# A change to a kernel

A Trainium2 kernel in Tile. Each change is traced through the code before it is run; then its result is given, and at the end why.

## The inputs

From the reference program:

~~~python
D_MODEL = 1024
BATCH = 1
SEQ = 256
DEPTH = 2
ATTN_HEADS = 8
ATTN_KV_HEADS = 2
ATTN_HEAD_DIM = D_MODEL // ATTN_HEADS
ATTN_WIDTH = ATTN_HEADS * ATTN_HEAD_DIM
ATTN_KV_WIDTH = ATTN_KV_HEADS * ATTN_HEAD_DIM
ATTN_ROT_DIM = ATTN_HEAD_DIM // 4
IDX_HEADS = 8
IDX_DIM = 64
IDX_ROT_DIM = IDX_DIM // 4
INDEX_TOPK = 256
Q_BLOCK = 128
ROPE_THETA = 500000.0
GDN_HEADS = 8
GDN_DK = 128
GDN_DV = 128
GDN_QK_WIDTH = GDN_HEADS * GDN_DK
GDN_WIDTH = GDN_HEADS * GDN_DV
GDN_QKV_WIDTH = 2 * GDN_QK_WIDTH + GDN_WIDTH
CONV_K = 4
CHUNK = 64
N_BRANCH = 2
NORM_EPS = 1e-6
IN_SPLITS = [
    ATTN_WIDTH,
    ATTN_KV_WIDTH,
    ATTN_KV_WIDTH,
    ATTN_WIDTH,
    IDX_HEADS * IDX_DIM,
    IDX_DIM,
    IDX_HEADS,
    GDN_QKV_WIDTH,
    GDN_WIDTH,
    GDN_HEADS,
    GDN_HEADS,
    N_BRANCH * D_MODEL,
]
IN_COLS = sum(IN_SPLITS)
IN_SPLIT_IDX = [sum(IN_SPLITS[:i + 1]) for i in range(len(IN_SPLITS) - 1)]
N_MIXERS = 4
HEADS_PER_GROUP = 4
NSA_HEADS = HEADS_PER_GROUP
def setup_inputs(seed=0):
    out = dict(first_inputs(seed))
    for name, value in second_inputs(seed + 1).items():
        if name != "x":
            out[name + "_2"] = value
    return out
def setup_inputs(seed=0):
    import zlib
    import numpy as np
    out = dict(_drawn_inputs(seed))
    spreads = {}
    factors = {'gdn_norm_gain': 2.714,
     'nsa_qk_gain_2': 4.113,
     'diff_qk_gain_2': 3.167,
     'gla_norm_2': 3.37,
     'hgrn_norm_2': 3.337,
     'ple_norm_2': 38.636,
     'diff_lambda_2': 4.219,
     'diff_norm_2': 5.619,
     'norm_ffn_2': 3.002}
    for name, (base, spread) in spreads.items():
        noise = np.random.default_rng([zlib.crc32(name.encode()), seed]).standard_normal(out[name].shape)
        drawn = base * np.exp(spread * noise) if base else spread * noise
        out[name] = __import__('jax').numpy.asarray(drawn.astype(out[name].dtype))
    for name, factor in factors.items():
        out[name] = (out[name] * factor).astype(out[name].dtype)
    return out
~~~

## The kernel

This version passes the check below. Parts that the changes do not touch are left out, as marked.

~~~python
import itertools
import math
from contextlib import ExitStack
import numpy as np
import concourse.bass as bass
import concourse.tile as tile
from concourse import mybir
F32 = mybir.dt.float32
F32R = mybir.dt.float32r
BF = mybir.dt.bfloat16
I32 = mybir.dt.int32
U32 = mybir.dt.uint32
# ... lines 13 to 15 left out
PSUM = bass.MemoryType.PSUM
T, D, P = 256, 1024, 128
KD = D // P
EPS = 1e-6
# ... lines 20 to 41 left out
        at = 0
        for nm, v in parts:
# ... lines 44 to 52 left out
def staggered(items, stages, lag=1):
    n = len(items)
    st = [None] * n
    for i in range(n + lag):
        if i < n:
            st[i] = stages[0](*items[i])
        if i >= lag:
            r = st[i - lag]
            for f in stages[1:]:
                r = f(r, *items[i - lag])
def interleave(*gens):
    gens = list(gens)
    while gens:
        for g in list(gens):
            if next(g, gens) is gens:
                gens.remove(g)
def halves(n):
    return [slice(i * 512, (i + 1) * 512) for i in range(n // 512)]
def load_w(k, srcs, ncol, kb=KD, name="raw"):
    k.nraw += 1
    pools = [k.wraw] * 4 + [k.wraw2] * k.nraw2 if k.nraw2 else [k.wraw]
    raw = pools[k.nraw % len(pools)].tile([P, kb, ncol], F32, tag="raw", name=name)
    c = 0
    for src in srcs if isinstance(srcs, (list, tuple)) else [srcs]:
        n = src.shape[1]
        k.nc.sync.dma_start(raw[:, :, c : c + n], src.rearrange("(k p) c -> p k c", p=P))
        c += n
    return raw
def split(k, raw_view, shape, tag="w"):
# ... lines 82 to 94 stand in the diff
    nc.tensor.matmul(out, lh, rl, start=False, stop=False)
    nc.tensor.matmul(out, ll, rh, start=False, stop=stop)
def chunks(k, src, ncol, nk=KD, kload=4, ksub=2):
    for k0 in range(0, nk, kload):
        rows = slice(k0 * P, (k0 + kload) * P)
        raw = load_w(k, [q[rows] for q in src] if isinstance(src, list) else src[rows], ncol, kload)
        for k1 in range(0, kload, ksub):
            yield k0 + k1, split(k, raw[:, k1 : k1 + ksub, :], [P, ksub, ncol])
def ahead(k, src, ncol):
    g = chunks(k, src, ncol)
    return itertools.chain([next(g), next(g)], g)
def proj_tok(k, src, ncol, hl, evac, kload=4, ksub=2, pre=None):
    nc = k.nc
    hi, lo = hl
    nk = hi.shape[1]
    ps = [k.pmm.tile([P, 512], F32, tag="mm", name=f"pt{tt}")[:, :ncol] for tt in range(2)]
    def go(tt, k0, w):
        sl = slice(tt * P, (tt + 1) * P)
        for j in range(ksub):
            kk = k0 + j
            mm3(nc, ps[tt], hi[:, kk, sl], lo[:, kk, sl], w[0][:, j, :], w[1][:, j, :], kk == 0, kk == nk - 1)
    prev = None
    for c in pre or chunks(k, src, ncol, nk, kload, ksub):
        go(0, *c)
        if prev:
            go(1, *prev)
        prev = c
    evac(0, ps[0])
    go(1, *prev)
    evac(1, ps[1])
# ... lines 125 to 131 stand in the diff
        n = min(lw, ncol - l0)
        raw = load_w(k, src[:, l0 : l0 + n], n)
        ps = k.pmm.tile([P, 512], F32, tag="mm", name="pc")
        done = []
        for c0 in range(0, n, P):
            w = min(P, n - c0)
            wh, wl = split(k, raw[:, :, c0 : c0 + w], [P, KD, w])
            o = ps[:w, 2 * c0 : 2 * c0 + 256]
            mm_ch(nc, o, wh, wl, hi, lo)
# ... lines 141 to 146 stand in the diff
def new_ss(k):
    k.ss = k.nrm.tile([P, 2, 2], F32, tag="ss", name="ss")
def sumsq(k, ss, tt, j, x, junk):
    k.nc.scalar.activation(junk, x, AF.Square, scale=D**-0.5, accum_out=ss[:, tt, j : j + 1])
def rms(k, ss, tt):
    ms = k.nrm.tile([P, 1], F32, tag="ms", name="nms")
    k.nc.vector.scalar_tensor_tensor(ms, ss[:, tt, 0:1], ss[:, tt, 1:2], k.eps, op0=ALU.add, op1=ALU.add)
    r = k.nrm.tile([P, 1], F32, tag="nr", name="nr", bufs=4)
    powm(k, r, ms, -0.5)
    return r
def next_gain(k):
    if k.gains:
        k.gain = k.nrm.tile([P, D], F32, tag="gain", name="gain", bufs=1)
        k.nc.sync.dma_start(k.gain, k.gains.pop(0).partition_broadcast(P))
def tile_T(k, hl, src, tt, qs=(0, 1)):
    nc = k.nc
    hi, lo = hl
    sl = slice(tt * P, (tt + 1) * P)
    for q in qs:
        pool, tag, bufs = ((k.pmm, "mm", None), (k.pmx, "gd", 2))[tt]
        pt = pool.tile([P, 512], F32, tag=tag, bufs=bufs, name="ptr").rearrange("p (a b) -> p a b", a=4)
# ... lines 168 to 177 left out
    hl = new_T(k)
    if xn is None:
        xn = k.wraw.tile([P, 2, D], F32, tag="raw", name="xn")
    for tt in range(2):
# ... lines 182 to 189 left out
    hl = new_T(k)
    xn = k.wraw.tile([P, 2, D], F32, tag="raw", name="xn")
    r1s = []
    for tt in range(2):
# ... lines 194 to 207 left out
        for tt in range(2):
# ... lines 209 to 225 left out
    for tt in range(2):
# ... lines 227 to 232 left out
    k.ident = k.c["ident"]
# ... lines 234 to 242 left out
    for tt in range(2):
# ... lines 244 to 250 left out
    pt = k.pmm.tile([P, 512], F32, tag="mm", name="pkt")[:, :96]
# ... lines 252 to 255 left out
def setup_rest(k, a):
    nc = k.nc
    k.identb = k.nrm.tile([P, P], BF, name="identb", bufs=1)
    nc.vector.tensor_copy(k.identb, k.ident)
    k.ntrib = k.nrm.tile([P, P], BF, name="ntrib", bufs=1)
    nc.vector.tensor_copy(k.ntrib, k.c["ntri"])
def bcast(k, name, src, n, q=None):
# ... lines 263 to 265 left out
def rope_setup(k, a):
    nc = k.nc
    cp = k.const
    with k.tc.tile_pool(name="rope", bufs=1) as sp:
# ... lines 270 to 274 left out
        for tt in range(2):
# ... lines 276 to 279 left out
        nl = sp.tile([P, 2, 24], F32, name="nl")
# ... lines 281 to 288 left out
        for _ in range(3):
# ... lines 290 to 306 left out
        nc.scalar.activation(k.cos, ab, AF.Sin, scale=-1.0, bias=hp)
# ... lines 308 to 321 left out
def block1_layer(k, a, l, hl, pre):
# ... lines 323 to 325 left out
    sm, big, un, one = k.b1pools
    if True:
        def bigt(name):
            return big.tile([P, 2048], F32, tag="big", name=name)
        def pst(name):
            return k.pmx.tile([P, 512], F32, tag="mx", bufs=3, name=name)
# ... lines 332 to 336 left out
            qi = sm.tile([P, 512], F32, tag="w2", name="qi", bufs=2)
# ... lines 338 to 343 left out
        proj_tok(k, None, 512, hl, ev_qi, pre=pre)
# ... lines 345 to 360 left out
        def ev_kic(b, ps):
            kt = sm.tile([P, T], F32, tag="w1", name="kic", bufs=6)[:72]
# ... lines 363 to 369 left out
        kc = bigt("kc").rearrange("p (h t) -> p h t", h=8)
        qc = bigt("qc").rearrange("p (h t) -> p h t", h=8)
        vt = bigt("vt").rearrange("p (t h d) -> p t h d", t=2, h=8)
        kds = bigt("kds").rearrange("p (a h d) -> p a h d", a=2, h=8)
        kd, St = kds[:, 0], kds[:, 1]
        rss = {n: pst("rss" + n)[:, :16].rearrange("p (t h) -> p t h", t=2) for n in "kq"}
        vsc = one.tile([P, 16], F32, name="vsc")
        bk = one.tile([P, 16], F32, name="bk")
        cq = one.tile([P, 16], F32, name="cq")
        def conv(cb, ps):
            col = lambda i: pk[:, i * 24 + cb : i * 24 + cb + 1]
            acc = sm.tile([P, T], F32, tag="w1", name="acc", bufs=6)
            nc.scalar.activation(acc, ps, AF.Copy, scale=col(3))
# ... lines 383 to 385 left out
            th = sm.tile([P, T], F32, tag="w1", name="th", bufs=6)
            nc.scalar.activation(th, acc, AF.Tanh, scale=0.5)
            return acc, th
        def silu2(out, acc, th):
            nc.vector.scalar_tensor_tensor(out, th, 1.0, acc, op0=ALU.add, op1=ALU.mult)
        def ev_qk(kind, dst):
            def ev(cb, ps):
                h = cb
                acc, th = conv(cb + (8 if kind == "k" else 0), ps)
                silu2(dst[:, h, :], acc, th)
                sq = sm.tile([P, T], F32, tag="w1", name="sq", bufs=6)
                nc.gpsimd.tensor_tensor(sq, dst[:, h, :], dst[:, h, :], op=ALU.mult)
                for tt in range(2):
# ... lines 399 to 408 stand in the diff
        powm(k, vsc, vsc, 0.5)
        wba = one.tile([P, KD, 16], F32, name="wba")
        nc.sync.dma_start(wba, w[:, 7240:7256].rearrange("(k p) c -> p k c", p=P))
        bah = one.tile([P, KD, 16], F32R, name="bah")
        bal = one.tile([P, KD, 16], F32R, name="bal")
        nc.scalar.copy(bah, wba)
        nc.vector.tensor_sub(bal, wba, bah)
        bp = pst("bap")
        mm_ch(nc, bp[:16, :T], bah, bal, hl[0], hl[1])
        bs = sm.tile([P, 512], F32, tag="w2", name="bas", bufs=2)[:16, :T]
        nc.scalar.copy(bs, bp[:16, :T])
        ba = pst("ba")[:, :32].rearrange("p (t n) -> p t n", t=2)
        for tt in range(2):
            nc.tensor.transpose(ba[:, tt, :], bs[:, tt * P : (tt + 1) * P], k.ident[:16, :16])
        S8 = [P, 2, 8]
        bt = one.tile(S8, F32, name="bt")
        nc.scalar.activation(bt, ba[:, :, 0:8], AF.Tanh, scale=0.5)
        nc.vector.tensor_scalar(bt, bt, 1.0, None, op0=ALU.add)
        y = one.tile(S8, F32, name="y")
        nc.vector.tensor_tensor(y, ba[:, :, 8:16], k.dtb[l][:, None, :].to_broadcast(S8), op=ALU.add)
        e = one.tile(S8, F32, name="e")
        nc.vector.scalar_tensor_tensor(e, y, -1.0, y, op0=ALU.mult, op1=ALU.max)
        nc.scalar.activation(e, e, AF.Exp, scale=-1.0)
# ... lines 432 to 445 left out
        nc.scalar.activation(k.alog[l], k.alog[l], AF.Exp)
        g = one.tile(S8, F32, name="g")
        nc.vector.scalar_tensor_tensor(g, y, -1.0, k.alog[l][:, None, :].to_broadcast(S8),
                                       op0=ALU.mult, op1=ALU.mult)
        gp = pst("gp")[:, :24]
        nc.tensor.matmul(gp[:, 0:16], c["triu"], g.rearrange("p t h -> p (t h)"), start=True, stop=True)
        nc.tensor.matmul(gp[:, 16:24], c["sl"], g[:, 0, :], start=True, stop=True)
        gc = one.tile([P, 24], F32, name="gc")
        nc.vector.tensor_copy(gc, gp)
        egc = one.tile([P, 8], F32, name="egc")
        nc.scalar.activation(egc, gc[:, 8:16], AF.Exp)
        kdec = one.tile([P, 8], F32, name="kdec")
        nc.scalar.activation(kdec, gc[:, 16:24], AF.Exp)
        nc.vector.tensor_scalar(bk, sk, 4 * EPS, None, op0=ALU.add)
# ... lines 460 to 476 stand in the diff
        def units():
            U = []
            for hg in range(2):
                u = K()
                u.hg, u.hs = hg, range(hg * 4, hg * 4 + 4)
                U.append(u)
            return U
        def inverse(tt, U):
            sl = slice(tt * P, (tt + 1) * P)
            col = lambda t_, hh: t_[:, tt * 8 + hh : tt * 8 + hh + 1]
            for u in U:
                gr = v4(gdt("gr"))
                u.d = un.tile(bc, F32, tag="d", name="d", bufs=4)
                for h, hh in enumerate(u.hs):
                    nc.tensor.matmul(gr[:, h, :], g[:, tt, hh : hh + 1].to_broadcast([P, P]), c["triu"],
                                     start=True, stop=True)
                for h, hh in enumerate(u.hs):
                    nc.vector.tensor_scalar(u.d[:, h, :], gr[:, h, :], col(gc, hh), 0.0,
                                            op0=ALU.subtract, op1=ALU.min)
                nc.scalar.activation(u.d, u.d, AF.Exp)
                nc.gpsimd.tensor_tensor(u.d, u.d, c["triu"][:, None, :].to_broadcast(bc), op=ALU.mult)
            yield
            for u in U:
                kkp = v4(gdt("kk"))
                u.at = un.tile(bc, F32, tag="at", name="at")
# ... lines 502 to 535 left out
            for s in (8, 16):
                ev = lambda ap: ap.rearrange("p h (b two s) -> p h b two s", two=2, s=s)
# ... lines 538 to 565 left out
            for s in (32, 64):
                prs = [(slice(b, b + s), slice(b + s, b + 2 * s)) for b in range(0, P, 2 * s)]
# ... lines 568 to 595 left out
        def outputs(tt, U):
            sl = slice(tt * P, (tt + 1) * P)
# ... lines 598 to 630 left out
            for u in U:
# ... lines 632 to 634 left out
                for h, hh in enumerate(u.hs):
                    nc.scalar.activation(ob[:, tt, hh, :], op[:, h, :], AF.Copy, scale=col(cq, hh))
            yield
            for u in U:
                if tt == 1:
                    qs = v4(gdt("qs"))
                    ec = sm.tile([P, 4], F32, tag="ec", name="ec")
                    nc.vector.tensor_mul(ec, egc[:, u.hg * 4 : u.hg * 4 + 4], cq[:, 8 + u.hg * 4 : 12 + u.hg * 4])
                    for h, hh in enumerate(u.hs):
                        nc.tensor.matmul(qs[:, h, :], qc[:, hh, sl], St[:, hh, :], start=True, stop=True)
                    for h, hh in enumerate(u.hs):
                        nc.vector.scalar_tensor_tensor(ob[:, 1, hh, :], qs[:, h, :], ec[:, h : h + 1],
                                                       ob[:, 1, hh, :], op0=ALU.mult, op1=ALU.add)
            yield
        U = [units(), units()]
        interleave(inverse(0, U[0]))
        def ev_v(cb, ps):
            acc, th = conv(cb + 16, ps)
            silu2(th, acc, th)
            pt = pst("vtp")
            for tt in range(2):
                nc.tensor.transpose(pt[:, tt * P : (tt + 1) * P], th[:, tt * P : (tt + 1) * P], k.ident)
# ... lines 657 to 664 stand in the diff
        for tt in range(2):
            S = P * (tt + 1)
            isc = one.tile([P, S], F32, name=f"isc{tt}")
            for hp in range(4):
                pe = pst("ie")
                po = pst("io")
                for j, ps in ((0, pe), (1, po)):
                    rows = slice(64 * j, 64 * j + 64)
                    nc.tensor.matmul(ps[:, :S], qiT[rows, hp, tt * P : (tt + 1) * P], kiT[rows, :S],
                                     start=True, stop=True)
                    r = sm.tile([P, T], F32, tag="w1", name="ir", bufs=6)
                    nc.scalar.activation(r[:, :S], ps[:, :S], AF.Relu)
                    h = 2 * hp + j
                    if h == 0:
                        nc.vector.tensor_scalar(isc, r[:, :S], wi[:, tt, h : h + 1], None, op0=ALU.mult)
                    else:
                        nc.vector.scalar_tensor_tensor(isc, r[:, :S], wi[:, tt, h : h + 1], isc,
                                                       op0=ALU.mult, op1=ALU.add)
            nc.vector.tensor_add(isc[:, S - P :], isc[:, S - P :], c["ntri38"])
            m8 = sm.tile([P, 8], F32, tag="m8", name="m8")
            for _ in range(8):
# ... lines 686 to 697 left out
        def ev_qa(hg):
            def ev(tt, ps):
                qt = sm.tile([P, 512], F32, tag="w2", name="qa", bufs=2)
                nc.scalar.copy(qt, ps)
                rope(k, nc.gpsimd, sm, qt, 4, P, 16, tt, 0)
                pt = pst("qat")
                for m in range(4):
                    nc.tensor.transpose(pt[:, m * P : (m + 1) * P], qt[:, m * P : (m + 1) * P], k.ident)
                nc.scalar.copy(qaT[:, hg * 4 : hg * 4 + 4, tt * P : (tt + 1) * P],
                               pt.rearrange("p (m t) -> p m t", m=4))
            return ev
        def ev_kv(tt, ps):
            qt = sm.tile([P, 512], F32, tag="w2", name="ka", bufs=2)
# ... lines 711 to 718 left out
        for hg in range(2):
            proj_tok(k, w[:, hg * 512 : (hg + 1) * 512], 512, hl, ev_qa(hg))
        oa = bigt("oa").rearrange("p (t h d) -> p t h d", t=2, h=8)
        sc = P**-0.5
        def at_a(tt, hp):
            S = P * (tt + 1)
            lp = pst("lg").rearrange("p (h s) -> p h s", h=2)
# ... lines 726 to 730 left out
            mx = sm.tile([P, 2], F32, tag="mx", name="mx", bufs=3)
            nc.vector.tensor_reduce(mx, lp[:, :, :S], axis=AX.X, op=ALU.max)
            nc.vector.tensor_scalar(mx, mx, -sc, None, op0=ALU.mult)
            su = sm.tile([P, 2], F32, tag="su", name="su", bufs=3)
            pr = sm.tile([P, 2, T], F32, tag="p2", name="pr", bufs=3)
            for j in range(2):
                nc.scalar.activation(pr[:, j, :S], lp[:, j, :S], AF.Exp, scale=sc, bias=mx[:, j : j + 1],
                                     accum_out=su[:, j : j + 1])
            nc.vector.reciprocal(su, su)
            return pr, su
        def at_b(r, tt, hp):
            pr, su = r
            pt = pst("prt").rearrange("p (h s t) -> p h s t", h=2, s=2)
            for j in range(2):
                for st in range(tt + 1):
                    nc.tensor.transpose(pt[:, j, st, :], pr[:, j, st * P : (st + 1) * P], k.ident)
            prT = sm.tile([P, 2, 2, P], F32, tag="p2", name="prT", bufs=3)
            nc.scalar.copy(prT[:, :, : tt + 1, :], pt[:, :, : tt + 1, :])
            return prT, su
        def at_c(r, tt, hp):
            prT, su = r
            po = pst("pv")[:, :256].rearrange("p (h d) -> p h d", h=2)
            for j in range(2):
                for st in range(tt + 1):
                    nc.tensor.matmul(po[:, j, :], prT[:, j, st, :], va[:, st, hp // 2, :],
                                     start=st == 0, stop=st == tt)
            for j in range(2):
                nc.vector.tensor_scalar(oa[:, tt, 2 * hp + j, :], po[:, j, :], su[:, j : j + 1], 0.25,
# ... lines 759 to 793 stand in the diff
            fg = bigt("fg")[:, :D]
            nc.sync.dma_start(fg, a["final_gain"].partition_broadcast(P))
        ml = new_T(k)
        wo = a["w_out"][l]
        pre = ahead(k, wo[:, :512], 512)
        for hg in range(2):
            hs = slice(hg * 4, hg * 4 + 4)
            js = slice(hg * 512, (hg + 1) * 512)
            for tt in range(2):
                o4 = ob[:, tt, hs]
# ... lines 804 to 807 left out
                nc.vector.tensor_tensor(o4, o4, G[1][:, tt, js].rearrange("p (h d) -> p h d", h=4), op=ALU.mult)
                nc.vector.tensor_scalar(ss, ss, 16.0 / P, 16 * EPS, op0=ALU.mult, op1=ALU.add)
                powm(k, ss, ss, -0.5)
                for h in range(4):
                    fh = oa[:, tt, hg * 4 + h]
                    nc.vector.scalar_tensor_tensor(fh, o4[:, h], ss[:, h : h + 1], fh, op0=ALU.mult, op1=ALU.add)
                tile_T(k, ml, oaf[:, tt], tt, (hg,))
# ... lines 815 to 818 left out
        def ev_o(j):
            def ev(tt, ps):
                js = slice(j * 512, (j + 1) * 512)
                o = k.x[:, tt, js]
                if l == 0:
                    nc.vector.tensor_add(o, xr[:, tt, js], ps)
                    sumsq(k, ss1, tt, j, o, ps)
                else:
                    r = xr[:, tt, js]
                    nc.vector.tensor_add(r, r, ps)
                    sumsq(k, ss1, tt, j, r, ps)
                    nc.vector.tensor_mul(o, r, fg[:, js])
                    sumsq(k, k.ss, tt, j, o, ps)
# ... lines 832 to 846 left out
    k.dtb, k.alog, k.ikg, k.gng = [], [], [], []
# ... lines 848 to 853 left out
def open_pools(k, es, raw_bufs=4, spl_bufs=3):
# ... lines 855 to 857 left out
    k.pmx = es.enter_context(tc.tile_pool(name="pmx", bufs=2, space=PSUM))
# ... lines 859 to 861 left out
    k.nrm = es.enter_context(tc.tile_pool(name="nrm", bufs=2))
# ... lines 863 to 865 left out
O_NSA, O_DIFF, O_GLA, O_HG = 0, 256, 512, 768
# ... lines 867 to 879 left out
        r.nsa = bcast(k, f"nsag{l}", a["nsa_qk_gain_2"][l].rearrange("g d -> (g d)"), 256)
        r.on = cp.tile([P, 3, 64], F32, name=f"on{l}")
        for j, nm in enumerate(("diff_norm_2", "gla_norm_2", "hgrn_norm_2")):
# ... lines 883 to 891 left out
def prepare_b2(k):
    nc = k.nc
    cp = k.const
    pt = k.pmm.tile([P, 512], F32, tag="mm", name="pct")[:, :70]
# ... lines 896 to 899 left out
    mx = cp.tile([P, 2], F32, name="lbm")
# ... lines 901 to 915 left out
    for l, r in enumerate(k.r2):
# ... lines 917 to 919 left out
        pr = cp.tile([P, 2, 32], F32, name=f"lamp{l}")
        nc.vector.tensor_tensor(pr, lv[:, :, 0, :], lv[:, :, 1, :], op=ALU.mult)
        s2 = cp.tile([P, 2], F32, name=f"lams{l}")
        nc.vector.tensor_reduce(s2, pr, axis=AX.X, op=ALU.add)
# ... lines 924 to 935 left out
def block2_mixers(k, a, l, hl, pre):
# ... lines 937 to 941 left out
    with ExitStack() as es:
        sm = es.enter_context(tc.tile_pool(name=f"b2s{l}", bufs=2))
        one = es.enter_context(tc.tile_pool(name=f"b2o{l}", bufs=1))
        def pst(name):
            return k.pmx.tile([P, 512], F32, tag="mx", bufs=3, name=name)
        def gdt(name):
            return k.pmx.tile([P, 512], F32, tag="gd", name=name)
        def w2(name):
            return sm.tile([P, 512], F32, tag="w2", name=name, bufs=3)
        def n2(name):
            return sm.tile([P, 512], F32, tag="n2", name=name, bufs=6)
        mix = one.tile([P, 2, D], F32, name="mix")
        dT = one.tile([P, 4, T], F32, name="dT")
# ... lines 955 to 973 left out
        proj_tok(k, None, 512, hl, ev_dqk, pre=pre)
# ... lines 975 to 979 left out
        nsa = one.tile([P, 2, 652], F32, name="nsa")
# ... lines 981 to 989 left out
        for tt in range(2):
# ... lines 991 to 999 left out
        qT = one.tile([P, 2, T], F32, name="nqT")
        kTs = one.tile([P, T], F32, name="nkTs")
        kTw = one.tile([P, T], F32, name="nkTw")
        for tt in range(2):
            gain = lambda i: r2.nsa[:, 64 * i : 64 * i + 64]
            qn = n2("qn").rearrange("p (g d) -> p g d", d=64)
            for g in range(6):
                src = [0, 64, 128, 192, 384, 512][g]
# ... lines 1008 to 1016 left out
            sl = slice(tt * P, (tt + 1) * P)
# ... lines 1018 to 1023 left out
        g3 = gates.rearrange("p t (h g) -> p t h g", g=3)
        def compressed():
# ... lines 1026 to 1049 left out
            for j in range(2):
# ... lines 1051 to 1054 left out
                th = n2("cth")[:15, :256]
# ... lines 1056 to 1104 left out
            for tt in range(2):
                nc.vector.tensor_tensor(pc_[:, tt], pc_[:, tt], cmx[:, tt, :, None].to_broadcast([P, 4, 16]),
                                        op=ALU.subtract)
            nc.scalar.activation(pc_, pc_, AF.Exp, scale=0.125)
            yield
            nc.vector.tensor_reduce(cmx, pc_[:, :, :, 0:15], axis=AX.X, op=ALU.add)
            nc.vector.reciprocal(cmx, cmx)
            nc.vector.tensor_tensor(cmx, cmx, g3[:, :, :, 0], op=ALU.mult)
            for tt in range(2):
                nc.vector.tensor_tensor(pc_[:, tt], pc_[:, tt], cok[:, tt : tt + 1, :].to_broadcast([P, 4, 16]),
                                        op=ALU.mult)
                nc.vector.tensor_tensor(pc_[:, tt], pc_[:, tt], cmx[:, tt, :, None].to_broadcast([P, 4, 16]),
                                        op=ALU.mult)
            pt = gdt("pct")
            for tt in range(2):
                nc.tensor.transpose(pt[:64, tt * P : (tt + 1) * P], pc_[:, tt].rearrange("p h n -> p (h n)"), k.ident)
            pcT = sm.tile([64, T], F32, tag="pcT", name="pcT")
            nc.scalar.copy(pcT, pt[:64, :T])
            yield
            oc = gdt("oc")
            for tt in range(2):
                nc.tensor.matmul(oc[:, tt * 256 : (tt + 1) * 256], pcT[:, tt * P : (tt + 1) * P],
                                 vbd.rearrange("p h d -> p (h d)"), start=True, stop=True)
# ... lines 1128 to 1199 stand in the diff
            e0, s0 = r
            prT = transposed(e0, tt, "dpt")
            po = pst("dpo")[:, :128].rearrange("p (n d) -> p n d", n=2)
            for n in range(2):
                h = 2 * n + par
                for st in range(tt + 1):
                    nc.tensor.matmul(po[:, n, :], prT[:, n, st, :], dv[:, st, 64 * h : 64 * h + 64],
                                     start=st == 0, stop=st == tt)
            for n in range(2):
                h = 2 * n + par
                nc.vector.tensor_scalar(mix[:, tt, O_DIFF + 64 * h : O_DIFF + 64 * h + 64], po[:, n, :],
                                        s0[:, n : n + 1], None, op0=ALU.mult)
            if par == 1:
                mv = mix[:, tt, O_DIFF : O_DIFF + 256].rearrange("p (g d) -> p g d", d=64)
                sq = n2("dsq")[:, :256].rearrange("p (g d) -> p g d", d=64)
# ... lines 1215 to 1217 left out
                nc.vector.tensor_scalar(ss, ss, 1.0 / 64, EPS, op0=ALU.mult, op1=ALU.add)
                powm(k, ss, ss, -0.5)
# ... lines 1220 to 1225 left out
        tc.cur_priority = first + 3000
# ... lines 1227 to 1243 left out
        def ev_rq(b, ps):
            if b >= 2:
                return ev_rf(b, ps)
            for j in range(2):
                rows = slice(64 * j, 64 * j + 64)
                nc.scalar.copy(k.qbh[rows, b, j, :], ps[rows])
        def ev_gqk(b, ps):
# ... lines 1251 to 1253 left out
            for j in range(4):
                rows = slice(32 * j, 32 * j + 32)
# ... lines 1256 to 1261 left out
        pt = k.pmm.tile([P, 512], F32, tag="mm", name="glt")
        for tt in range(2):
# ... lines 1264 to 1274 left out
        nc.scalar.activation(ya, ya, AF.Exp, scale=-1.0)
        nc.scalar.activation(ya, ya, AF.Ln, bias=1.0)
# ... lines 1277 to 1279 left out
        last, tc.cur_priority = tc.cur_priority, first
        for _ in comp:
            pass
        first, tc.cur_priority = tc.cur_priority, last
# ... lines 1284 to 1289 left out
        for h in range(4):
            rows = slice(32 * h, 32 * h + 32)
            nc.gpsimd.tensor_tensor(pgk[rows, 0, :], k.qbg[rows, h, :], kcat[rows, 0, :], op=ALU.mult)
        for cb in range(2):
            for j in range(2):
                rows = slice(64 * j, 64 * j + 64)
# ... lines 1296 to 1298 left out
        for tt in range(2):
            sl = slice(tt * P, (tt + 1) * P)
# ... lines 1301 to 1307 left out
        for s in LEVELS:
# ... lines 1309 to 1335 left out
            for tt in range(2):
                sl = slice(tt * P, (tt + 1) * P)
                hs = slice(tt * 64, (tt + 1) * 64)
# ... lines 1339 to 1356 left out
        nc.scalar.activation(E, E, AF.Exp)
# ... lines 1358 to 1361 left out
        nc.vector.tensor_tensor(Qg, k.qbg[:, :, P:], E[:, 0:1, P:].to_broadcast([P, 4, P]), op=ALU.mult)
        for cb in range(2):
            nc.gpsimd.tensor_tensor(Qh[:, cb], k.qbh[:, cb, :, P:], E[:, 1 + cb : 2 + cb, P:].to_broadcast([P, 2, P]),
# ... lines 1365 to 1367 left out
        nc.tensor.matmul(pg, Kt[:, 0, :P], Qg, start=True, stop=True)
        for cb in range(2):
            nc.tensor.matmul(ph[:, 2 * cb : 2 * cb + 2], Kt[:, 1 + cb, :P], Qh[:, cb], start=True, stop=True)
        nc.scalar.copy(AX_[:, 0:4, :], pg)
        nc.scalar.copy(AX_[:, 4:8, :], ph)
        last, tc.cur_priority = tc.cur_priority, first
        def map_a(kind, tt, m):
            return (nsa_a, diff_a)[kind](kind, tt, m)
        def map_b(r, kind, tt, m):
            return (nsa_b, diff_b)[kind](r, kind, tt, m)
        staggered([(kind, tt, m) for tt in range(2) for m in range(2) for kind in (1, 0)], [map_a, map_b])
        tc.cur_priority = last
        def silu2(out, ps, n):
            th = w2("sth")[:, :n]
            nc.scalar.activation(th, ps, AF.Tanh, scale=0.5)
            nc.vector.scalar_tensor_tensor(out, th, 1.0, ps, op0=ALU.add, op1=ALU.mult)
        def ev_rio(tt, ps):
            nc.scalar.copy(vv[:, tt, 1, :], ps[:, :256])
            silu2(og[:, tt, 1, :], ps[:, 256:], 256)
        proj_tok(k, w[:, 1948:2204], 256, hl, lambda tt, ps: silu2(og[:, tt, 0, :], ps, 256), kload=8, ksub=4)
        proj_tok(k, w[:, 2716:3228], 512, hl, ev_rio)
# ... lines 1389 to 1392 left out
        for tt in range(2):
            po = gdt("gpo").rearrange("p (h d) -> p h d", h=8)
            for h in range(8):
                v = lambda st: vv[:, st, h // 4, 64 * (h % 4) : 64 * (h % 4) + 64]
                if tt == 1:
                    nc.tensor.matmul(po[:, h, :], AX_[:, h, :], v(0), start=True, stop=False)
                nc.tensor.matmul(po[:, h, :], k.AT[:, tt, h, :], v(tt), start=tt == 0, stop=True)
            for h in range(8):
                nc.vector.scalar_tensor_tensor(mix[:, tt, O_GLA + 64 * h : O_GLA + 64 * h + 64],
                                               vv[:, tt, h // 4, 64 * (h % 4) : 64 * (h % 4) + 64],
                                               dg[:, tt, h : h + 1], po[:, h, :], op0=ALU.mult, op1=ALU.add)
# ... lines 1404 to 1419 left out
        def ev_o(j):
            def ev(tt, ps):
                o = k.x[:, tt, j * 512 : (j + 1) * 512]
                nc.vector.tensor_add(o, o, ps)
                sumsq(k, k.ss, tt, j, o, ps)
# ... lines 1425 to 1428 left out
def ple_setup(k, a, l, pool, sm):
    pp = pool.tile([P, 2, D], F32, name=f"ple_pp{l}")
    nc = k.nc
    pr = sm.tile([P, 2, 256], F32, tag="h", name="ple_p")
    nc.sync.dma_start(pr, a["p_2"][l, 0].rearrange("(t p) d -> p t d", p=P))
    ph = sm.tile([P, 2, T], F32R, tag="hh", name="ple_h", bufs=3)
    pl = sm.tile([P, 2, T], F32R, tag="hl", name="ple_l", bufs=3)
    pt = k.pmm.tile([P, 512], F32, tag="mm", name="plet").rearrange("p (a b) -> p a b", a=2)
    for j in range(2):
        for tt in range(2):
# ... lines 1439 to 1441 left out
    def ev(j):
        return lambda tt, ps: nc.scalar.activation(pp[:, tt, j * 512 : (j + 1) * 512], ps, AF.Copy, scale=0.5)
# ... lines 1444 to 1448 left out
def ple(k, a, l, pp, sm, pre):
    nc = k.nc
    wg = a["ple_w_gate_2"][l]
    hl = norm_T(k)
    if l == 0:
        new_ss(k)
    def ev(j):
        def f(tt, ps):
            th = sm.tile([P, 512], F32, tag="pth", name="pth")
            nc.scalar.activation(th, ps, AF.Tanh, scale=0.5)
            sl = slice(j * 512, (j + 1) * 512)
            nc.vector.scalar_tensor_tensor(th, th, 1.0, pp[:, tt, sl], op0=ALU.add, op1=ALU.mult)
            o = k.x[:, tt, sl]
            nc.vector.tensor_add(o, o, th)
            if l == 0:
                sumsq(k, k.ss, tt, j, o, ps)
            else:
                nc.sync.dma_start(a["out"][0, tt * P : (tt + 1) * P, sl], o)
        return f
    for j in range(2):
        proj_tok(k, wg[:, j * 512 : (j + 1) * 512], 512, hl, ev(j), pre=None if j else pre)
def ffn_dense(k, a, l):
    nc, tc = k.nc, k.tc
    with tc.tile_pool(name="ff", bufs=2) as sm, tc.tile_pool(name="ff1", bufs=1) as one:
        pp = ple_setup(k, a, l, one, sm)
        wg, wu, wd = a["ffn_w_gate_2"][0], a["ffn_w_up_2"][0], a["ffn_w_down_2"][0]
        def down(fb, hh, hl_, dw):
            dh, dl = split(k, dw, [P, D])
# ... lines 1477 to 1482 left out
        for f0 in range(0, F, 256):
            rg = load_w(k, wg[:, f0 : f0 + 256], 256)
            ru = load_w(k, wu[:, f0 : f0 + 256], 256)
            if f0 == 0:
                pre = [split(k, r[:, :, :P], [P, KD, P]) for r in (rg, ru)]
                hi, lo = norm_T(k)
                acc = [[k.pmx.tile([P, 512], F32, tag=("mx", "gd")[tt], bufs=(3, 2)[tt], name=f"fa{tt}{j}")
                        for j in range(2)] for tt in range(2)]
            rd = load_w(k, wd[f0 : f0 + 256, :], D, 2)
            for b in range(2):
# ... lines 1493 to 1497 left out
                th = sm.tile([P, T], F32, tag="fth", name="fth", bufs=3)
# ... lines 1499 to 1501 left out
                hh = sm.tile([P, T], F32R, tag="hh", name="hh", bufs=3)
                hl_ = sm.tile([P, T], F32R, tag="hl", name="hl", bufs=3)
# ... lines 1504 to 1510 left out
        for tt in range(2):
# ... lines 1512 to 1518 left out
def moe(k, a, l):
# ... lines 1520 to 1525 left out
    ):
# ... lines 1527 to 1537 left out
        hl = norm_T(k, xn)
        mxt = lambda name: k.pmx.tile([P, 512], F32, tag="mx", bufs=3, name=name)
# ... lines 1540 to 1544 left out
        for tt in range(2):
# ... lines 1546 to 1552 left out
        s2 = one.tile([P, 2, 8], F32, name="sel2")
        cmb = one.tile([P, 2, 8], F32, name="cmb")
        wt = one.tile([P, 2, 2], F32, name="wt")
        for tt in range(2):
# ... lines 1557 to 1565 left out
        for tt in range(2):
# ... lines 1567 to 1575 left out
        nc.tensor.matmul(pp_, c["su"], sel.rearrange("p t e -> p (t e)"), start=True, stop=False)
# ... lines 1577 to 1581 left out
        for tt in range(2):
# ... lines 1583 to 1585 left out
        for tt in range(2):
# ... lines 1587 to 1604 left out
                    ps = k.pmx.tile([P, 512], F32, tag="mx", bufs=3, name="gat").rearrange("p (b s) -> p b s", b=4)
# ... lines 1606 to 1611 left out
            pt = k.pmx.tile([P, 512], F32, tag="mx", bufs=3, name="owt")[:, :T]
# ... lines 1613 to 1635 left out
            pt = k.pmx.tile([P, 512], F32, tag="mx", bufs=3, name="hT").rearrange("p (b s) -> p b s", b=4)
            for b in range(4):
                nc.tensor.transpose(pt[:, b], h[:, b * P : (b + 1) * P], k.ident)
            hh = sm.tile([P, 4, P], F32R, tag="hh", name="hh", bufs=3)
            hl_ = sm.tile([P, 4, P], F32R, tag="hl", name="hl", bufs=3)
# ... lines 1641 to 1643 left out
        def down(e, f0, h2, st):
            if f0 == 0:
                st.acc = [k.pmx.tile([P, 512], F32, tag="gd", name=f"ya{j}") for j in range(2)]
            for b0 in range(0, 4, 2):
                raw = load_w(k, wd[e, f0 + b0 * P : f0 + (b0 + 2) * P, :], D, 2)
                for b in range(2):
                    dh, dl = split(k, raw[:, b], [P, D])
# ... lines 1651 to 1735 left out
~~~

## The check

Each version is built for the chip and then run in the instruction-level simulator with its race detector on. The run must end, and the outputs must be finite and agree with the reference within bounds. A version can fail by a data race, a semaphore race, a deadlock, NaN or inf, wrong values, a read of memory that it has not written, or a refusal by the build. The simulator fills memory that was never written with NaN and refuses most reads of bytes that still belong to an earlier tile. Tile gives a tile its slot at its first write; tiles of one tag take their slots in the order in which the code first writes them, while other ready work may be reordered; a deadlock over slots is found when the kernel is built. The race detector takes semaphore waits and drains, with what follows from them, as order. Queue order serves between TensorE's matmuls and transposes, except in the row-tile case below; on another engine it does not order a compute instruction's write after an earlier compute instruction's read, whatever the distance. It also counts as data races, when nothing orders them, two engines on one PSUM bank and 32-partition quadrant, reads included; two matmuls from different row tiles of one tiling mode into one bank and quadrant; and two Pool instructions in which different Q7 cores both read or both write the same 16 partitions, the cores being counted from each operand's start partition. A wait on an engine's compute instruction covers its earlier compute instructions. Most reads of SBUF or PSUM bytes last written under another tensor's name are refused, padding included.

## Change 1, to the kernel above

~~~diff
--- before.py
+++ after.py
@@ -82,13 +82,10 @@
     nc = k.nc
     hi = k.wspl.tile(shape, F32R, tag=tag + "h", name="whi")
     lo = k.wspl.tile(shape, F32R, tag=tag + "l", name="wlo")
+    nc.scalar.copy(hi, raw_view)
     k.nsplit += 1
     eng = nc.gpsimd if (k.gp_every and k.nsplit % k.gp_every == 0) else nc.vector
-    here = k.tc.cur_priority
-    k.tc.cur_priority = max(here - 1000, 0)
-    nc.scalar.copy(hi, raw_view)
     eng.tensor_sub(lo, raw_view, hi)
-    k.tc.cur_priority = here + 2
     return hi, lo
 def mm3(nc, out, lh, ll, rh, rl, start, stop):
     nc.tensor.matmul(out, lh, rh, start=start, stop=False)
@@ -125,7 +122,7 @@
 def mm_ch(nc, o, wh, wl, hi, lo, sl=slice(0, T)):
     for kk in range(KD):
         mm3(nc, o[:, sl], wh[:, kk, :], wl[:, kk, :], hi[:, kk, sl], lo[:, kk, sl], kk == 0, kk == KD - 1)
-def proj_ch(k, src, ncol, hl, evac, lw=256):
+def proj_ch_steps(k, src, ncol, hl, evac, lw=256):
     nc = k.nc
     hi, lo = hl
     for l0 in range(0, ncol, lw):
@@ -141,6 +138,9 @@
             done.append(((l0 + c0) // P, o))
         for b, o in done:
             evac(b, o)
+        yield
+def proj_ch(k, src, ncol, hl, evac):
+    interleave(proj_ch_steps(k, src, ncol, hl, evac))
 def powm(k, out, in_, e):
     n = in_.shape[1]
     return k.nc.gpsimd.tensor_tensor(out, in_, k.pw[e][:, :n], op=ALU.pow)
@@ -399,10 +399,10 @@
                     nc.tensor.matmul(rss[kind][:, tt, h : h + 1], sq[:, tt * P : (tt + 1) * P], k.ones,
                                      start=True, stop=True)
             return ev
-        def run_ch(c0, n, ev):
-            proj_ch(k, w[:, c0 : c0 + n], n, hl, ev)
+        def conv_steps(c0, ev):
+            return proj_ch_steps(k, w[:, c0 : c0 + 1024], 1024, hl, ev)
         k.gp_every = 4
-        run_ch(4168, 1024, ev_qk("k", kc))
+        interleave(conv_steps(4168, ev_qk("k", kc)))
         sk = one.tile([P, 16], F32, name="sk")
         nc.vector.tensor_copy(sk, rss["k"].rearrange("p t h -> p (t h)"))
         nc.vector.tensor_scalar(vsc, sk, 0.25, EPS, op0=ALU.mult, op1=ALU.add)
@@ -460,17 +460,6 @@
         nc.vector.reciprocal(bk, bk)
         nc.vector.scalar_tensor_tensor(bk, bk, 0.5, bt.rearrange("p t h -> p (t h)"),
                                        op0=ALU.mult, op1=ALU.mult)
-        run_ch(3144, 1024, ev_qk("q", qc))
-        for hg in range(2):
-            pt = pst("kt")
-            for h in range(4):
-                nc.tensor.transpose(pt[:, h * P : (h + 1) * P], kc[:, hg * 4 + h, 0:P], k.ident)
-            for h in range(4):
-                hh = hg * 4 + h
-                nc.scalar.activation(kd[:, hh, :], pt[:, h * P : (h + 1) * P], AF.Copy, scale=kdec[:, hh : hh + 1])
-        nc.vector.tensor_scalar(cq, rss["q"].rearrange("p t h -> p (t h)"), 128.0, 512 * EPS,
-                                op0=ALU.mult, op1=ALU.add)
-        powm(k, cq, cq, -0.5)
         ob = vt
         bc = [P, 4, P]
         v4 = lambda ap: ap.rearrange("p (h i) -> p h i", h=4)
@@ -657,8 +646,48 @@
             for tt in range(2):
                 nc.scalar.activation(vt[:, tt, cb, :], pt[:, tt * P : (tt + 1) * P], AF.Copy,
                                      scale=vsc[:, tt * 8 + cb : tt * 8 + cb + 1])
-        run_ch(5192, 1024, ev_v)
+        def ev_z(b, j):
+            def ev(tt, ps):
+                th = sm.tile([P, 512], F32, tag="w2", name="gth", bufs=2)
+                nc.scalar.activation(th, ps, AF.Tanh, scale=0.5)
+                o = G[b][:, tt, j * 512 : (j + 1) * 512]
+                nc.vector.scalar_tensor_tensor(o, th, 1.0, ps, op0=ALU.add, op1=ALU.mult)
+                if b == 0:
+                    v = oaf[:, tt, j * 512 : (j + 1) * 512]
+                    nc.gpsimd.tensor_tensor(v, v, o, op=ALU.mult)
+            return ev
+        def ev_g(b, j):
+            def ev(tt, ps):
+                th = sm.tile([P, 512], F32, tag="w2", name="gth", bufs=2)
+                nc.scalar.activation(th, ps, AF.Tanh, scale=0.5)
+                o = (oaf if b == 0 else k.x)[:, tt, j * 512 : (j + 1) * 512]
+                nc.vector.scalar_tensor_tensor(o, th, 1.0, o, op0=ALU.add, op1=ALU.mult)
+                if b == 1:
+                    v = o.rearrange("p (h d) -> p h d", h=4)
+                    nc.gpsimd.tensor_tensor(v, v, k.gng[l][:, None, :].to_broadcast([P, 4, P]), op=ALU.mult)
+            return ev
+        def gate(b, j):
+            proj_tok(k, w[:, 7256 + b * 1024 + j * 512 : 7256 + b * 1024 + (j + 1) * 512], 512, hl, ev_g(b, j))
+        def zed(b, j):
+            c0 = (1536, 6216)[b] + j * 512
+            proj_tok(k, w[:, c0 : c0 + 512], 512, hl, ev_z(b, j))
+        G = [None, k.x]
+        other = [(zed, 0), (zed, 1), (gate, 0), (gate, 1)]
+        for i, _ in enumerate(itertools.chain(conv_steps(3144, ev_qk("q", qc)), conv_steps(5192, ev_v))):
+            if i % 2:
+                f, j = other.pop(0)
+                f(1, j)
         k.gp_every = 0
+        for hg in range(2):
+            pt = pst("kt")
+            for h in range(4):
+                nc.tensor.transpose(pt[:, h * P : (h + 1) * P], kc[:, hg * 4 + h, 0:P], k.ident)
+            for h in range(4):
+                hh = hg * 4 + h
+                nc.scalar.activation(kd[:, hh, :], pt[:, h * P : (h + 1) * P], AF.Copy, scale=kdec[:, hh : hh + 1])
+        nc.vector.tensor_scalar(cq, rss["q"].rearrange("p t h -> p (t h)"), 128.0, 512 * EPS,
+                                op0=ALU.mult, op1=ALU.add)
+        powm(k, cq, cq, -0.5)
         interleave(outputs(0, U[0]), inverse(1, U[1]))
         interleave(outputs(1, U[1]))
         keep = []
@@ -759,35 +788,12 @@
                                         op0=ALU.mult, op1=ALU.mult)
         staggered([(tt, hp) for tt in range(2) for hp in range(4)], [at_a, at_b, at_c])
         oaf = oa.rearrange("p t h d -> p t (h d)")
-        G = [bigt("g0").rearrange("p (t d) -> p t d", t=2), k.x]
-        def ev_z(b, j):
-            def ev(tt, ps):
-                th = sm.tile([P, 512], F32, tag="w2", name="gth", bufs=2)
-                nc.scalar.activation(th, ps, AF.Tanh, scale=0.5)
-                o = G[b][:, tt, j * 512 : (j + 1) * 512]
-                nc.vector.scalar_tensor_tensor(o, th, 1.0, ps, op0=ALU.add, op1=ALU.mult)
-                if b == 0:
-                    v = oaf[:, tt, j * 512 : (j + 1) * 512]
-                    nc.gpsimd.tensor_tensor(v, v, o, op=ALU.mult)
-            return ev
-        def ev_g(b, j):
-            def ev(tt, ps):
-                th = sm.tile([P, 512], F32, tag="w2", name="gth", bufs=2)
-                nc.scalar.activation(th, ps, AF.Tanh, scale=0.5)
-                o = (oaf, k.x)[b][:, tt, j * 512 : (j + 1) * 512]
-                nc.vector.scalar_tensor_tensor(o, th, 1.0, o, op0=ALU.add, op1=ALU.mult)
-                if b == 1:
-                    v = o.rearrange("p (h d) -> p h d", h=4)
-                    nc.gpsimd.tensor_tensor(v, v, k.gng[l][:, None, :].to_broadcast([P, 4, P]), op=ALU.mult)
-            return ev
+        G[0] = bigt("g0").rearrange("p (t d) -> p t d", t=2)
         if l == 0:
             k.pk.append(packed(k, a, 1))
-        for b, zc in ((1, 6216), (0, 1536)):
+        for f in (zed, gate):
             for j in range(2):
-                proj_tok(k, w[:, zc + j * 512 : zc + (j + 1) * 512], 512, hl, ev_z(b, j))
-        for b in (1, 0):
-            for j in range(2):
-                proj_tok(k, w[:, 7256 + b * 1024 + j * 512 : 7256 + b * 1024 + (j + 1) * 512], 512, hl, ev_g(b, j))
+                f(0, j)
         xr = bigt("xr").rearrange("p (t d) -> p t d", t=2)
         nc.sync.dma_start(xr, k.xd[l])
         if l == 1:
@@ -1128,72 +1134,82 @@
             for tt in range(2):
                 nc.scalar.copy(mix[:, tt, O_NSA : O_NSA + 256], oc[:, tt * 256 : (tt + 1) * 256])
         def softmax_map(lp, S, n, sc, name):
-            mx = sm.tile([P, n], F32, tag="mx", name="mx", bufs=8)
+            mx = sm.tile([P, 4], F32, tag="mx", name="mx", bufs=8)[:, :n]
             nc.vector.tensor_reduce(mx, lp, axis=AX.X, op=ALU.max)
             nc.vector.tensor_scalar(mx, mx, -sc, None, op0=ALU.mult)
-            su = sm.tile([P, n], F32, tag="su", name="su", bufs=12)
-            pr = n2(name).rearrange("p (n s) -> p n s", n=n)
+            su = sm.tile([P, 4], F32, tag="su", name="su", bufs=12)[:, :n]
+            pr = n2(name)[:, : n * S].rearrange("p (n s) -> p n s", n=n)
             for j in range(n):
-                nc.scalar.activation(pr[:, j, :S], lp[:, j, :], AF.Exp, scale=sc, bias=mx[:, j : j + 1],
+                nc.scalar.activation(pr[:, j], lp[:, j, :], AF.Exp, scale=sc, bias=mx[:, j : j + 1],
                                      accum_out=su[:, j : j + 1])
             return pr, su
-        def transposed(pr, tt, name):
-            pt = pst(name).rearrange("p (n s t) -> p n s t", n=2, s=2)
+        def logits(names, tt, q, kT):
+            S = P * (tt + 1)
+            if tt:
+                lps = [pst(nm).rearrange("p (n s) -> p n s", n=2) for nm in names]
+            else:
+                b = pst(names[0]).rearrange("p (g n s) -> p g n s", g=2, n=2)
+                lps = [b[:, g] for g in range(2)]
             for n in range(2):
-                for st in range(tt + 1):
-                    nc.tensor.transpose(pt[:, n, st, :], pr[:, n, st * P : (st + 1) * P], k.ident)
-            prT = n2(name + "T").rearrange("p (n s t) -> p n s t", n=2, s=2)
-            nc.scalar.copy(prT[:, :, : tt + 1], pt[:, :, : tt + 1])
+                for g in range(2):
+                    nc.tensor.matmul(lps[g][:, n, :], q(g, n), kT(g, n)[:, :S], start=True, stop=False)
+                for g in range(2):
+                    nc.tensor.matmul(lps[g][:, n, S - P : S], k.identb, k.ntrib, start=False, stop=True)
+            return lps if tt else [b.rearrange("p g n s -> p (g n) s")]
+        def transposed(prs, tt, name):
+            S = tt + 1
+            n = prs.shape[1]
+            pt = pst(name)[:, : n * S * P].rearrange("p (n s t) -> p n s t", n=n, s=S)
+            for i in range(n):
+                for st in range(S):
+                    nc.tensor.transpose(pt[:, i, st, :], prs[:, i, st * P : (st + 1) * P], k.ident)
+            prT = n2(name + "T")[:, : n * S * P].rearrange("p (n s t) -> p n s t", n=n, s=S)
+            nc.scalar.copy(prT, pt)
             return prT
         def nsa_a(kind, tt, m):
-            S = P * (tt + 1)
             sl = slice(tt * P, (tt + 1) * P)
-            lps = [pst(f"nl{j}").rearrange("p (n s) -> p n s", n=2) for j in range(2)]
-            for n, kT in enumerate((kTs, kTw)):
-                for j in range(2):
-                    rows = slice(64 * j, 64 * j + 64)
-                    nc.tensor.matmul(lps[j][:, n, :S], qT[rows, m, sl], kT[rows, :S], start=True, stop=False)
-                for j in range(2):
-                    nc.tensor.matmul(lps[j][:, n, S - P : S], k.identb, k.ntrib, start=False, stop=True)
+            rows = lambda j: slice(64 * j, 64 * j + 64)
+            lps = logits(("nl0", "nl1"), tt, lambda j, n: qT[rows(j), m, sl], lambda j, n: (kTs, kTw)[n][rows(j)])
             r = []
-            for j in range(2):
-                pr, su = softmax_map(lps[j][:, :, :S], S, 2, 0.125, "npr")
+            for i, lp in enumerate(lps):
+                pr, su = softmax_map(lp, P * (tt + 1), lp.shape[1], 0.125, "npr")
                 nc.vector.reciprocal(su, su)
-                nc.vector.tensor_tensor(su, su, g3[:, tt, 2 * m + j, 1:3], op=ALU.mult)
+                hs = slice(2 * m + i, 2 * m + i + 1) if tt else slice(2 * m, 2 * m + 2)
+                s2 = su.rearrange("p (h n) -> p h n", n=2)
+                nc.vector.tensor_tensor(s2, s2, g3[:, tt, hs, 1:3], op=ALU.mult)
                 r.append((pr, su))
             return r
         def nsa_b(r, kind, tt, m):
+            prTs = [transposed(pr, tt, "npt") for pr, _ in r]
+            po = pst("npo")[:, :256].rearrange("p (n d) -> p n d", n=4)
+            for i in range(4):
+                prT = prTs[i // 2][:, i % 2] if tt else prTs[0][:, i]
+                vo = (448, 576)[i % 2]
+                for st in range(tt + 1):
+                    nc.tensor.matmul(po[:, i, :], prT[:, st, :], nsa[:, st, vo : vo + 64],
+                                     start=st == 0, stop=st == tt)
             for j in range(2):
                 h = 2 * m + j
-                pr, su = r[j]
-                prT = transposed(pr, tt, "npt")
-                po = pst("npo")[:, :128].rearrange("p (n d) -> p n d", n=2)
-                for n in range(2):
-                    vo = (448, 576)[n]
-                    for st in range(tt + 1):
-                        nc.tensor.matmul(po[:, n, :], prT[:, n, st, :], nsa[:, st, vo : vo + 64],
-                                         start=st == 0, stop=st == tt)
                 o = mix[:, tt, O_NSA + 64 * h : O_NSA + 64 * h + 64]
-                for n in range(2):
-                    nc.vector.scalar_tensor_tensor(o, po[:, n, :], su[:, n : n + 1], o, op0=ALU.mult, op1=ALU.add)
+                su = r[j][1] if tt else r[0][1][:, 2 * j : 2 * j + 2]
+                nc.vector.scalar_tensor_tensor(o, po[:, 2 * j, :], su[:, 0:1], o, op0=ALU.mult, op1=ALU.add)
+                nc.vector.scalar_tensor_tensor(o, po[:, 2 * j + 1, :], su[:, 1:2], o, op0=ALU.mult, op1=ALU.add)
         dsc = 32**-0.5
         def diff_a(kind, tt, par):
-            S = P * (tt + 1)
             sl = slice(tt * P, (tt + 1) * P)
-            lps = [pst(f"dl{cc}").rearrange("p (n s) -> p n s", n=2) for cc in range(2)]
-            for n in range(2):
-                for cc in range(2):
-                    rows = slice(32 * (2 * par + cc), 32 * (2 * par + cc) + 32)
-                    nc.tensor.matmul(lps[cc][:, n, :S], dT[rows, n, sl], dT[rows, 2 + n, :S], start=True, stop=False)
-                for cc in range(2):
-                    nc.tensor.matmul(lps[cc][:, n, S - P : S], k.identb, k.ntrib, start=False, stop=True)
-            e0, s0 = softmax_map(lps[0][:, :, :S], S, 2, dsc, "de0")
-            e1, s1 = softmax_map(lps[1][:, :, :S], S, 2, dsc, "de1")
+            rows = lambda cc: slice(32 * (2 * par + cc), 32 * (2 * par + cc) + 32)
+            lps = logits(("dl0", "dl1"), tt, lambda cc, n: dT[rows(cc), n, sl], lambda cc, n: dT[rows(cc), 2 + n])
+            es = [softmax_map(lp, P * (tt + 1), lp.shape[1], dsc, "de") for lp in lps]
+            if tt:
+                (e0, s0), (e1, s1) = es
+            else:
+                e, s_ = es[0]
+                e0, s0, e1, s1 = e[:, 0:2], s_[:, 0:2], e[:, 2:4], s_[:, 2:4]
             nc.vector.reciprocal(s1, s1)
             nc.vector.scalar_tensor_tensor(s1, s1, r2.nlam, s0, op0=ALU.mult, op1=ALU.mult)
             nc.vector.reciprocal(s0, s0)
             for n in range(2):
-                nc.vector.scalar_tensor_tensor(e0[:, n, :S], e1[:, n, :S], s1[:, n : n + 1], e0[:, n, :S],
+                nc.vector.scalar_tensor_tensor(e0[:, n], e1[:, n], s1[:, n : n + 1], e0[:, n],
                                                op0=ALU.mult, op1=ALU.add)
             return e0, s0
         def diff_b(r, kind, tt, par):
~~~

### Trace

1. The hunks in order.
- `split`: the priority boost is removed; the tiles `hi` and `lo` and both instructions stay.
- `proj_ch` becomes the generator `proj_ch_steps`, with one `yield` per 256-column load, plus a wrapper. PSUM tag "mm".
- `run_ch` becomes `conv_steps`; the k convolution runs through `interleave`.
- The q convolution, the `kd` transposes ("kt", tag "mx") and `cq` are moved later.
- `ev_z`, `ev_g`, `gate` and `zed` are defined earlier. Branch 1 (writes to `k.x`) is interleaved with the q and v convolutions. `kd` and `cq` follow.
- `G[0]` is allocated at the old place; branch 0 runs `zed`, then `gate`.
- Block 2: `softmax_map` gets new shapes; the new `logits` packs both groups into one "mx" tile when `tt == 0`; `transposed`, `nsa_a`, `nsa_b` and `diff_a` are rewritten.

2. `split`. `nc.scalar.copy(hi, raw_view)` still precedes `eng.tensor_sub(lo, raw_view, hi)` in trace order, so Tile draws the same read-after-write edge. The removed lines are priorities and carry no wait. Only the schedule shifts.

3. `proj_ch_steps`. With `ncol = 1024` and `lw = 256`, `l0` runs 0, 256, 512, 768, which gives four yields, each after both `evac` calls. The wrapper drops `lw`; a caller passing it would stand in lines left out. The k path traces the same instructions as before.

4. The moved q convolution. Question: does anything read `qc` before it is written? `interleave(inverse(0, U[0]))` now comes before `conv_steps(3144, ev_qk("q", qc))`. The printed part of `inverse` reads `g`, `gc` and `c["triu"]` and opens `kkp`. Most of lines 502 to 595 are left out, so whether `inverse` reads `qc` is not decided here. The printed readers of `qc` and `cq` lie in `outputs`, which runs after the moved block. `kd` is written before `interleave(outputs(0, ...))`.

5. Slots of tag "mx" (bufs=3) in block 1. `rss["q"]` is first written at i = 0 of the chain. It is last read by the `cq` line after the loop, so it holds one slot through i = 7. `rss["k"]` is released after `sk`. From i = 4 to 7, `ev_v` takes `pst("vtp")` twice per step, each released by its two activations. Then "kt" is taken twice. Two slots rotate, and none of these tiles needs `cq` to be released. `zed` and `gate` use "mm" and "w2" only. No cycle appears in the printed lines.

6. The interleaved branch 1. The chain has 8 steps, and `i % 2` fires at 1, 3, 5, 7, popping `(zed,0)`, `(zed,1)`, `(gate,0)`, `(gate,1)`. The list is exactly emptied. `ev_z(1, j)` writes `k.x[:, tt, j*512:(j+1)*512]` before `ev_g(1, j)` reads it. `oaf if b == 0 else k.x` does not evaluate the unbound `oaf` for b = 1. Columns: 6216 + 1024 = 7240, the start of `wba`; the gate covers 8280 to 9304, as before. `hl` is formed before the layer, and the residual returns through `k.xd[l]`. Readers of `k.x` between the two places would be in lines left out.

7. Branch 0. `G[0]` is set before `zed(0, j)`. The order zed 0, zed 1, gate 0, gate 1 on `oaf` matches the old order for b = 0.

8. `logits` at `tt == 0`, S = 128. `b` is one 512-column fp32 tile, 2 KiB per partition, one bank. `lps[g][:, n, :]` covers columns g·256 + n·128 onward: 0 and 256 for n = 0, then 128 and 384 for n = 1. Every output spans 128 partitions, all four quadrants. The first item of `staggered` is `(kind=1, tt=0, m=0)`, which calls `diff_a` with `par = 0`. The n = 0 trip issues:
- matmul A: columns 0 to 127, `dT[0:32, 0, sl]` against `dT[0:32, 2]`, `start=True`.
- matmul B: columns 256 to 383, `dT[32:64, 0, sl]` against `dT[32:64, 2]`, `start=True`.
- two mask matmuls with `start=False`.

Question: what orders A and B? The Trainium skill, "TensorE: Matmul & The Clock Gate", says that the row tile follows the operands' start partition and that K=32 matmuls in distinct row groups run concurrently. A is row tile 0 and B is row tile 32, in the same 32-row mode. They are adjacent on TensorE, write disjoint columns and have no data edge, so only queue order stands between them. The Trainium skill, "PSUM — Partial Sum Buffer", states that different row tiles may not access one bank at once and that this raises a collision. The old code gave each `cc` its own tile, `pst(f"dl{cc}")`, and so its own bank. That separation is gone. This is a bank conflict between A and B, on every schedule.

9. The same in `nsa_a` at `tt == 0`: `rows(0)` is 0:64 and `rows(1)` is 64:128, two 64-row tiles back to back into one bank. A second conflict of the same kind follows one item later. With `par = 1` the rows are 64:96 and 96:128, again distinct.

10. Written-bits in that bank. B has `start=True`, which by the same PSUM page clears the bits of the whole bank on the quadrants written. A's columns 0 to 127 lose their bits. The mask matmul for g = 0, `start=False`, then overwrites columns 0 to 127 with `ntrib` instead of adding. For g = 1 it adds correctly. At n = 1 the same happens to columns 128 to 255. Group 0 logits become the mask alone. The softmax stays finite, since the unmasked entries give the row maximum, but the values are wrong. This fault arises at the instruction after B.

11. `logits` at `tt == 1`. S = 256, there are two tiles, and `lps[g][:, n, :]` is 256 wide, matching `kT[:, :256]`. In each bank the n = 0 group ends before n = 1 starts. The row tiles write separate banks, as the old code did.

12. Shapes. At `tt == 0`, `softmax_map` has n = 4 and n·S = 512, filling `n2`; `mx` and `su` are [P, 4], fully written. At `tt == 1`, n = 2 and only `[:, :2]` is touched. `s2` is [P,2,2] against `g3[:, 0, 2m:2m+2, 1:3]`, or [P,1,2] at `tt == 1`. `transposed` uses 512 columns for `nsa` and for `diff` at `tt == 1`, and 256 for `diff` at `tt == 0`; it copies only written columns. In `nsa_b`, index i = 2j + n matches `(g n)` and `vo`; the four groups in `po` run one after another with full 128-row operands. `e[:, 0:2]` and `e[:, 2:4]` map to cc = 0 and 1.

13. Weighing. Block 1 shows no fault in its printed lines. Two faults are certain in block 2 at `tt == 0`. The row-tile conflict of step 8 occurs at matmul B of the first `diff_a`. The overwrite of step 10 comes an instruction later. The forecast is that the race detector reports the PSUM bank conflict between matmuls from row tiles 0 and 32 in tile "dl0".

Verdict before the run: it fails with a data race (chance of passing: 2 in 100).

### Result

The version failed with a data race.

~~~text
PsumBankConflict: PSUM bank conflict (core 0): PE WRITE(dl0_8467) and the earlier PE WRITE(dl0_8467) both use PSUM bank 7, partitions 0-31, and nothing orders them: the earlier instruction is PE instruction #3973 and engine PE is only synchronized with PE instructions through #3939. PSUM collision: two Tensor Engine matmuls from different row tiles (stationary operands at SBUF partitions 0 and 32, tiling mode 32x128) write the same PSUM bank quadrant (partitions 0-127 and 0-127) without ordering. The PE array runs different row tiles of one tiling mode concurrently; on trn2 this is NRT error 1004 (PSUM_COLLISION) at 4 or more fp32 columns per matmul and silently wrong sums at 1-2 columns.
Prior Instruction I-8468 :  PE Matmult out=[dt.float32@dl0_8467_set:[[512, 128], [1, 128]]] in=[dt.float32@dT_7491_set+512:[[1024, 32], [1, 128]], dt.float32@dT_7491_set:[[1024, 32], [1, 128]]] start_tensor_calc=True stop_tensor_calc=False tile_size=(32, 128) tile_position=(0, 0) 
Current Instruction I-8469 :  PE Matmult out=[dt.float32@dl0_8467_set+256:[[512, 128], [1, 128]]] in=[dt.float32@dT_7491_set+33280:[[1024, 32], [1, 128]], dt.float32@dT_7491_set+32768:[[1024, 32], [1, 128]]] start_tensor_calc=True stop_tensor_calc=False tile_size=(32, 128) tile_position=(32, 0) 
~~~

## Trying a fix

Step 8 found it: I-8468 and I-8469 are its matmuls A and B, row tiles 0 and 32 of mode 32x128, both into dl0_8467, bank 7, the second at offset 256. Separate banks per row tile also cure steps 9 and 10; packing can follow in SBUF.

~~~diff
--- before.py
+++ after.py
@@ -1134,21 +1134,18 @@
             for tt in range(2):
                 nc.scalar.copy(mix[:, tt, O_NSA : O_NSA + 256], oc[:, tt * 256 : (tt + 1) * 256])
-        def softmax_map(lp, S, n, sc, name):
+        def softmax_map(lps, S, n, sc, name):
             mx = sm.tile([P, 4], F32, tag="mx", name="mx", bufs=8)[:, :n]
-            nc.vector.tensor_reduce(mx, lp, axis=AX.X, op=ALU.max)
+            for i, lp in enumerate(lps):
+                nc.vector.tensor_reduce(mx[:, 2 * i : 2 * i + 2], lp, axis=AX.X, op=ALU.max)
             nc.vector.tensor_scalar(mx, mx, -sc, None, op0=ALU.mult)
             su = sm.tile([P, 4], F32, tag="su", name="su", bufs=12)[:, :n]
             pr = n2(name)[:, : n * S].rearrange("p (n s) -> p n s", n=n)
             for j in range(n):
-                nc.scalar.activation(pr[:, j], lp[:, j, :], AF.Exp, scale=sc, bias=mx[:, j : j + 1],
+                nc.scalar.activation(pr[:, j], lps[j // 2][:, j % 2, :], AF.Exp, scale=sc, bias=mx[:, j : j + 1],
                                      accum_out=su[:, j : j + 1])
             return pr, su
         def logits(names, tt, q, kT):
             S = P * (tt + 1)
-            if tt:
-                lps = [pst(nm).rearrange("p (n s) -> p n s", n=2) for nm in names]
-            else:
-                b = pst(names[0]).rearrange("p (g n s) -> p g n s", g=2, n=2)
-                lps = [b[:, g] for g in range(2)]
+            lps = [pst(nm)[:, : 2 * S].rearrange("p (n s) -> p n s", n=2) for nm in names]
             for n in range(2):
                 for g in range(2):
@@ -1156,5 +1153,5 @@
                 for g in range(2):
                     nc.tensor.matmul(lps[g][:, n, S - P : S], k.identb, k.ntrib, start=False, stop=True)
-            return lps if tt else [b.rearrange("p g n s -> p (g n) s")]
+            return [[lp] for lp in lps] if tt else [lps]
         def transposed(prs, tt, name):
             S = tt + 1
@@ -1173,5 +1170,5 @@
             r = []
             for i, lp in enumerate(lps):
-                pr, su = softmax_map(lp, P * (tt + 1), lp.shape[1], 0.125, "npr")
+                pr, su = softmax_map(lp, P * (tt + 1), 2 * len(lp), 0.125, "npr")
                 nc.vector.reciprocal(su, su)
                 hs = slice(2 * m + i, 2 * m + i + 1) if tt else slice(2 * m, 2 * m + 2)
@@ -1200,5 +1197,5 @@
             rows = lambda cc: slice(32 * (2 * par + cc), 32 * (2 * par + cc) + 32)
             lps = logits(("dl0", "dl1"), tt, lambda cc, n: dT[rows(cc), n, sl], lambda cc, n: dT[rows(cc), 2 + n])
-            es = [softmax_map(lp, P * (tt + 1), lp.shape[1], dsc, "de") for lp in lps]
+            es = [softmax_map(lp, P * (tt + 1), 2 * len(lp), dsc, "de") for lp in lps]
             if tt:
                 (e0, s0), (e1, s1) = es
~~~

Each `g` now writes its own bank, and in each bank the group for `n = 0` closes before `n = 1` starts, so neither the collision nor the lost written-bits remains. At `tt == 0` one four-column `mx`, `su` and `pr` still serve both groups, in the order `2g + n` that the consumers index. Two of three "mx" slots are taken, as at `tt == 1`. The remaining risk is a fault in later code that the stopped run hid. Chance of passing: 88 in 100.

The patched version passed the check.

The run confirms the repair in the simulator; the patched version was not run on a chip. It cures the fault: each `g` gets its own bank, so the two matmuls need no wait between them. It gives up the shared PSUM tile and the single reduction at `tt == 0`; the packed softmax tiles stay. No run tested steps 9 and 10 alone. Of the try's "one four-column `mx`, `su` and `pr`", only `mx` and `su` have four columns; `pr` holds four maps of 128 columns.

## Why change 1 failed

The Trainium skill, "PSUM — Partial Sum Buffer", decides it: matmuls from different row tiles of one tiling mode may not write one bank and quadrant unsynchronized, even in disjoint columns. Tile leaves two TensorE accesses to one bank in queue order only. Before the change, ``pst(f"dl{cc}")`` gave each row tile its own bank. A chip would meet the fault too: that page gives error 1004 from 4 fp32 columns per matmul, and these write 128.

The trace in hindsight. Step 8 decided it, with the right pair, columns and row tiles. Step 5 is wrong in one detail: `zed` and `gate` do not use "mm" and "w2" only, since `proj_tok` also takes "raw", "wh" and "wl" tiles through `load_w` and `split`; none of these is "mx", so its conclusion on that tag stands. Step 4 is wrong that the printed readers of `qc` and `cq` lie in `outputs`: `ev_qk` also reads `qc` as `dst` when it forms `sq`, and `powm(k, cq, cq, -0.5)` reads `cq`. Both reads follow their writes in the moved code, so the order it found there stands. The failing run stopped before steps 9 and 10 could show, and the patched version has neither fault. Step 10's "The softmax stays finite" rested on the values of `ntri`, which are not printed. Steps 3, 4 and 6 rested partly on left-out lines: callers of `proj_ch`, the body of `inverse`, and readers of `k.x`; step 5 spoke of the printed lines alone. The patched version leaves block 1 and `proj_ch` as the change made them and passed, which closes those doubts for the simulator check; that settles nothing about the chip.

To carry over. When a change merges two PSUM tiles into column ranges of one bank, compare the operands' start partitions for the matmuls that write it, since different row tiles of one tiling mode may not write one bank and quadrant without a wait or an explicit drain. Also check that, in one bank and quadrant, no `start=True` falls between another group's start and its last accumulating matmul.
